# A change to a kernel

A Trainium2 kernel in Tile. Each change is traced through the code before it is run; then its result is given, and at the end why.

## The inputs

From the reference program:

~~~python
D_MODEL = 1024
BATCH = 1
SEQ = 512
DEPTH = 1
ATT_HEADS = 8
ATT_KV_HEADS = 2
ATT_HEAD_DIM = 128
ATT_GROUP = ATT_HEADS // ATT_KV_HEADS
ROPE_THETA = 500000.0
ROPE_FRACTION = 4
IDX_HEADS = 4
IDX_DIM = 64
TOPK_MAX = 256
Q_BLOCK = 128
SSM_EXPAND = 2
SSM_D_INNER = SSM_EXPAND * D_MODEL
SSM_HEAD_DIM = 64
SSM_HEADS = SSM_D_INNER // SSM_HEAD_DIM
SSM_GROUPS = 4
SSM_STATE = 128
SSM_CONV = 4
SSM_CHUNK = 128
N_BRANCHES = 2
EPS = 1e-6
ATT_Q_DIM = ATT_HEADS * ATT_HEAD_DIM
ATT_KV_DIM = ATT_KV_HEADS * ATT_HEAD_DIM
ATT_ROT_DIM = ATT_HEAD_DIM // ROPE_FRACTION
IDX_ROT_DIM = IDX_DIM // ROPE_FRACTION
SSM_CONV_DIM = SSM_D_INNER + 2 * SSM_GROUPS * SSM_STATE
IN_SPLITS = (ATT_Q_DIM, ATT_KV_DIM, ATT_KV_DIM, ATT_Q_DIM, IDX_HEADS * IDX_DIM, IDX_DIM, IDX_HEADS,
             SSM_D_INNER, SSM_CONV_DIM, SSM_HEADS, N_BRANCHES * D_MODEL)
IN_DIM = sum(IN_SPLITS)
CHUNK = 64
ATTN_HEAD_DIM = 64
ATTN_WIDTH = D_MODEL // 2
ATTN_HEADS = ATTN_WIDTH // ATTN_HEAD_DIM
def setup_inputs(seed=0):
    out = dict(first_inputs(seed))
    for name, value in second_inputs(seed + 1).items():
        if name != "x":
            out[name + "_2"] = value
    return out
def setup_inputs(seed=0):
    import zlib
    import numpy as np
    out = dict(_drawn_inputs(seed))
    spreads = {}
    factors = {'ada_b': 5.642,
     'q_norm_g': 8.0,
     'k_norm_g': 8.0,
     'idx_k_ln_g': 8.0,
     'idx_k_ln_b': 8.0,
     'conv_b': 8.0,
     'd_skip': 4.357,
     'ssm_norm_g': 2.681,
     'norm1_gain_2': 7.149,
     'attn_q_gain_2': 8.0,
     'attn_k_gain_2': 8.0,
     'attn_out_gain_2': 64.0,
     'dn_a_log_2': 3.39,
     'dn_out_gain_2': 22.613,
     'norm2_gain_2': 38.056,
     'peer_query_gain_2': 36.248,
     'attn_rel_bias_2': 4.335}
    for name, (base, spread) in spreads.items():
        noise = np.random.default_rng([zlib.crc32(name.encode()), seed]).standard_normal(out[name].shape)
        drawn = base * np.exp(spread * noise) if base else spread * noise
        out[name] = jnp.asarray(drawn.astype(out[name].dtype))
    for name, factor in factors.items():
        out[name] = (out[name] * factor).astype(out[name].dtype)
    return out
~~~

## The kernel

This version passes the check below. Parts that the changes do not touch are left out, as marked.

~~~python
from contextlib import ExitStack
import numpy as np
import concourse.bass as bass
import concourse.tile as tile
from concourse import mybir
F32 = mybir.dt.float32
F32R = mybir.dt.float32r
F16 = mybir.dt.float16
I32 = mybir.dt.int32
I16 = mybir.dt.int16
U32 = mybir.dt.uint32
AF = mybir.ActivationFunctionType
OP = mybir.AluOpType
AX = mybir.AxisListType
PSUM = bass.MemoryType.PSUM
DRAM = bass.MemoryType.DRAM
P = 128
T = 512
NT = 4
EPS = 1e-6
class Kernel:
# ... lines 22 to 27 left out
    def t(self, pool, shape, dt=F32, tag=None, bufs=None):
        self.n += 1
        kw = {}
        if bufs is not None:
            kw["bufs"] = bufs
        return pool.tile(shape, dt, tag=tag, name=f"{tag}_{self.n}", **kw)
# ... lines 34 to 37 left out
    def split(self, src, hi, lo, scale=None, eng=None):
        nc = self.nc
        eng = eng or nc.vector
# ... lines 41 to 46 left out
    def wload(self, src, eng=None):
        n = 1
        for s in src.shape[1:]:
            n *= s
        raw = self.t(self.wp, [P, 1024], F32, "wr", 4)[:, :n]
        hi = self.t(self.wp, [P, 1024], F32R, "wh", 3)[:, :n]
        lo = self.t(self.wp, [P, 1024], F32R, "wl", 3)[:, :n]
        self.nc.sync.dma_start(raw, src.rearrange("p a b -> p (a b)"))
        self.split(raw, hi, lo, eng=eng)
        b = src.shape[2]
        return hi.rearrange("p (a b) -> p a b", b=b), lo.rearrange("p (a b) -> p a b", b=b)
    def mm3(self, ps, ah, al, bh, bl, first, last):
        mm = self.nc.tensor.matmul
        mm(ps, ah, bh, start=first, stop=False)
        mm(ps, ah, bl, start=False, stop=False)
        self.mm = mm(ps, al, bh, start=False, stop=last)
    def gemm_t(self, src, kb, rhs, ps=None, eng=None):
        if ps is None:
            ps = self.t(self.pg, [P, T], F32, "g")
        for k0 in range(0, kb, 8):
            wh, wl = self.wload(src[:, k0:k0 + 8, :], eng)
            for k in range(8):
# ... lines 69 to 75 stand in the diff
            for t in range(NT):
                for k in range(2):
                    hh, hl = rhs[k0 + k]
                    tt = slice(t * P, t * P + P)
                    f, l = k0 + k == 0, k0 + k == 7
                    mm = self.nc.tensor.matmul
# ... lines 82 to 87 stand in the diff
        if narrow:
            r = []
            for x in parts:
                p = self.t(self.pa, [P, T], F32, "a")[:, :NT]
                for t in range(NT):
                    nc.tensor.matmul(p[:, t:t + 1], x[:, t * P:t * P + P], self.ones[:, 0:1], start=True, stop=True)
                r.append(p)
            return r
        p = self.t(self.pa, [P, T], F32, "a")
# ... lines 97 to 104 left out
    def rstd_bcast(self, pool, ss, scale, tag, narrow=False, mid=None):
        nc = self.nc
        ss = self.colsum(pool, tag, ss, narrow)
        sh = [P, NT, P]
# ... lines 109 to 118 left out
        ss = ss if isinstance(ss, list) else [ss]
        n = ss[0].shape[1]
        v = self.t(pool, [P, n], F32, tag + "_v")
        nc.vector.tensor_scalar(v, ss[0], scale, EPS, op0=OP.mult, op1=OP.add)
# ... lines 123 to 125 left out
        nc.gpsimd.tensor_tensor(r, v, self.mhalf.to_broadcast([P, n]), op=OP.pow)
# ... lines 127 to 131 left out
        self.ones = c("ones", [P, P])
        nc.vector.memset(self.ones, 1.0)
        self.ident = c("ident", [P, P])
        nc.gpsimd.affine_select(self.ident, self.ones, [[-1, P]], OP.is_equal, 0.0, base=0, channel_multiplier=1)
        self.tri = c("tri", [P, P])
        nc.gpsimd.affine_select(self.tri, self.ones, [[1, P]], OP.is_ge, 0.0, base=0, channel_multiplier=-1)
# ... lines 138 to 141 left out
        self.count = c("count", [P, P], F16)
        nc.gpsimd.iota(self.count, [[1, P]], base=0, channel_multiplier=0, allow_small_or_imprecise_dtypes=True)
        self.mhalf = c("mhalf", [P, 1])
# ... lines 145 to 150 left out
        nc.scalar.activation(s, c, AF.Tanh, scale=0.5)
# ... lines 152 to 159 left out
    def sq_add(self, pool, tag, x, k, n, bufs=2, acc=None, one=False):
        nc = self.nc
        if k == 0:
            self.sqa = self.t(pool, [P, T], F32, *(acc or (tag + "a", 1)))
            nc.scalar.activation(self.sqa, x, AF.Square)
            return
        sq = self.t(pool, [P, T], F32, tag, bufs)
        nc.scalar.activation(sq, x, AF.Square)
        if k < n - 1 or one:
            nc.gpsimd.tensor_add(self.sqa, self.sqa, sq)
        if k == n - 1:
            self.ss = [self.sqa] if one else [self.sqa, sq]
# ... lines 172 to 193 stand in the diff
            cp = st.enter_context(tc.tile_pool(name="cp", bufs=1))
            self.cp = cp
            self.wp = st.enter_context(tc.tile_pool(name="wp", bufs=3))
            self.pgst = ExitStack()
            self.pg = self.pgst.enter_context(tc.tile_pool(name="pg", bufs=4, space=PSUM))
            self.pa = self.pgst.enter_context(tc.tile_pool(name="pa", bufs=4, space=PSUM))
# ... lines 200 to 204 left out
    def layer1(self, st0):
        tc, nc, I = self.tc, self.nc, self.i
        cp = self.cp
        with ExitStack() as st:
            hp = st.enter_context(tc.tile_pool(name="hp", bufs=1, side="right"))
            mod = cp.tile([P, 24], F32, tag="mod1", name="mod1")
            G1 = cp.tile([P, 8], F32, tag="G1", name="G1")
            hs = [(self.t(hp, [P, T], F32R, f"hh{k}"), self.t(hp, [P, T], F32R, f"hl{k}")) for k in range(8)]
            with ExitStack() as s0:
                p0 = s0.enter_context(tc.tile_pool(name="p0", bufs=1))
                sc = self.silu_c(p0, "c_b")
                acc = p0.tile([P, 16], F32, tag="acc", name="acc1")
                xs = []
                for k in range(8):
                    x = self.t(p0, [P, T], F32, f"x{k}")
                    nc.sync.dma_start(x, I["xT"][:, k, :])
                    xs.append(x)
                ab = self.load(p0, "ada_b", [P, 24])
                ng = self.load(p0, "norm_g", [P, 8])
                self.ws = []
                def pre(k):
                    if k in (1, 2, 4, 6):
                        k0 = 2 * len(self.ws)
# ... lines 228 to 235 stand in the diff
                for k in range(8):
                    sq = self.t(p0, [P, T], F32, "nm_sq", 4)
                    nc.scalar.activation(sq, xs[k], AF.Square)
                    if k not in (0, 6):
                        nc.vector.tensor_add(sq, sq, sp)
                    if k in (5, 7):
                        ss.append(sq)
                    sp = sq
# ... lines 244 to 248 left out
            with ExitStack() as s1:
                self.ap = s1.enter_context(tc.tile_pool(name="at", bufs=1, reuse_waits="tile"))
                self.sp = s1.enter_context(tc.tile_pool(name="sp", bufs=1, reuse_waits="tile"))
                with tc.tile_pool(name="ap0", bufs=1, side="right", reuse_waits="tile") as self.ap0:
# ... lines 253 to 258 left out
                xs = self.ssd_x(0, hs)
                for g in range(4):
                    y = self.ssd_scan(g, xs)
                    zz = self.ssd_z(g, hs)
                    if g < 3:
                        xs = self.ssd_x(g + 1, hs)
                    self.ssd_gate(g, y, zz)
            self.est = ExitStack()
            self.ep = self.est.enter_context(tc.tile_pool(name="ep", bufs=1, reuse_waits="tile"))
# ... lines 268 to 287 left out
        src = ang
# ... lines 289 to 312 left out
    def att1_pre(self, hs):
        tc, nc, I = self.tc, self.nc, self.i
        ap, a0 = self.ap, self.ap0
        self.rope_tables(a0)
        G = nc.gpsimd
# ... lines 318 to 324 left out
        ps = self.gemm_n(I["w_idx"], 356, hs, G, self.ws)
# ... lines 326 to 353 left out
        ps = self.gemm_n(I["w_kv"], 512, hs)
# ... lines 355 to 370 left out
        sq = self.t(a0, [P, NT, 64], F32, "ln_sq")
        nc.vector.tensor_reduce(s, km, axis=AX.X, op=OP.add)
        nc.vector.tensor_scalar(s, s, -1.0 / 64, None, op0=OP.mult)
        sh = [P, NT, 64]
# ... lines 375 to 377 left out
        nc.vector.tensor_reduce(s2, sq, axis=AX.X, op=OP.add)
# ... lines 379 to 396 left out
        for hp in range(2):
# ... lines 398 to 404 left out
        for i in (1, 2, 3):
            N = P * (i + 1)
# ... lines 407 to 440 left out
        self.late = late
        self.pump(8)
    def pump(self, n):
        for _ in range(n):
            if self.bg:
                self.bg.pop(0)()
    def att1_head(self, h, hs):
# ... lines 448 to 450 left out
        nc.scalar.activation(tz, z, AF.Tanh, scale=0.5)
# ... lines 452 to 455 left out
        for i in range(NT):
            N = P * (i + 1)
# ... lines 458 to 463 left out
    def soft(self, s, N, bias, scale, o, vsb, nb=2):
# ... lines 465 to 471 left out
        nc.scalar.activation(pr, pr, AF.Exp, bias=nm, accum_out=sm)
# ... lines 473 to 502 left out
        nc.scalar.activation(e, e, AF.Exp, scale=-1.0)
# ... lines 504 to 513 left out
    def ssd_pre(self, hs):
        tc, nc, I = self.tc, self.nc, self.i
# ... lines 516 to 526 left out
        sh = [P, NT, 32]
# ... lines 528 to 536 left out
        for nm, lhs in (("ecum", self.tri), ("cdec", self.ones), ("dst", self.gt)):
            ps = self.t(self.pa, [P, T], F32, "a")[:, :P]
# ... lines 539 to 541 left out
            f[nm] = y
        self.ecum, self.cdec = f["ecum"], f["cdec"]
        self.dt2 = self.t(sp, sh, F32, "dt2")
# ... lines 545 to 551 stand in the diff
            self.pump(2)
            if b == 3:
                self.late()
# ... lines 555 to 563 left out
        sh = [P, 4, P]
# ... lines 565 to 573 left out
    def ssd_x(self, g, hs):
        xs = []
# ... lines 576 to 592 left out
    def ssd_scan(self, g, xs):
# ... lines 594 to 610 left out
        hh = slice(8 * g, 8 * g + 8)
        sh = [P, 8, 64]
        state = None
        def decays(c):
            ms = []
# ... lines 616 to 624 left out
        for c in range(NT):
            cc = slice(c * P, c * P + P)
            px = self.t(self.pa, [P, T], F32, "a")
# ... lines 628 to 630 left out
            xc = self.t(sp, sh, F32, "xc", 2)
            nc.vector.tensor_mul(xc, px3, self.dt[:, c, hh].unsqueeze(2).to_broadcast(sh))
            if c < NT - 1:
                xd = self.t(sp, sh, F32, "xd", 1)
                nc.vector.tensor_mul(xd, px3, self.dt2[:, c, hh].unsqueeze(2).to_broadcast(sh))
            ms, nx = nx, decays(c + 1) if c < NT - 1 else None
            if c > 0:
                po = self.t(self.pa, [P, T], F32, "a")
                nc.tensor.matmul(po, C[:, cc], state.rearrange("p h d -> p (h d)"), start=True, stop=True)
# ... lines 640 to 654 stand in the diff
                nc.tensor.matmul(pst, bn[:, c], xd.rearrange("p h d -> p (h d)"), start=True, stop=True)
                p3 = pst.rearrange("p (h d) -> p h d", h=8)
                ns = self.t(sp, sh, F32, "st", 2)
                if state is None:
                    nc.scalar.activation(ns, p3, AF.Copy)
                else:
                    nc.gpsimd.tensor_mul(ns, state, self.cdec[:, c, hh].unsqueeze(2).to_broadcast(sh))
# ... lines 662 to 674 left out
    def gate(self, m, hs, out):
        gp = self.gemm_t(self.i["w_g"][m], 8, hs)
        self.nc.scalar.activation(out, gp, AF.Tanh, scale=0.5)
    def out1(self, st, hs):
# ... lines 679 to 684 stand in the diff
            x = ehalf[m // 4][:, m % 4]
            self.gate(m, hs, x)
            half.append(x)
            self.pump(1 if m else 0)
        def parts(dram, n, tag):
            res = []
            for b in range(n):
                raw = self.t(op, [P, T], F32, "o_raw", 2)
                nc.sync.dma_start(raw, dram[b])
                hi = self.t(op, [P, T], F32R, f"{tag}h{b}")
                lo = self.t(op, [P, T], F32R, f"{tag}l{b}")
# ... lines 696 to 704 left out
        ms = []
        for m in range(8):
# ... lines 707 to 712 left out
            hi = self.t(op, [P, T], F32R, f"ph{m}")
            lo = self.t(op, [P, T], F32R, f"pl{m}")
# ... lines 715 to 718 left out
        ex = [self.t(self.ep, [P, 4, T], F32, f"e{j}") for j in range(2)]
        for m in range(8):
            x = self.t(op, [P, T], F32, "o_raw", 2)
            nc.sync.dma_start(x, I["xT"][:, m, :])
            ps = self.gemm_t(I["w_o"][m], 8, ms)
            y = ex[m // 4][:, m % 4]
            nc.vector.scalar_tensor_tensor(y, ps, self.gate1[:, m:m + 1], x, op0=OP.mult, op1=OP.add)
# ... lines 726 to 731 stand in the diff
        acc = cp.tile([P, 48], F32, tag="acc2", name="acc2")
        ab1 = self.load(pool, "ada_b", [P, 24])
        ab2 = self.load(pool, "ada_b2", [P, 48])
        cur = {}
        def blk(cname, wname, b, out, ab):
# ... lines 737 to 752 left out
    def layer2(self, st0):
        tc, nc, I = self.tc, self.nc, self.i
        cp, mod2 = self.cp, self.mod2
        with ExitStack() as st:
            lp = self.lp = st.enter_context(tc.tile_pool(name="lp", bufs=1, reuse_waits="tile"))
            G = self.load(lp, "norm1_g2", [P, 8])
            nc.vector.scalar_tensor_tensor(G, mod2[:, 8:16], 1.0, G, op0=OP.add, op1=OP.mult)
            with tc.tile_pool(name="hp2", bufs=1, side="right", reuse_waits="tile") as hp:
                hs = [(self.t(hp, [P, T], F32R, f"hh{k}"), self.t(hp, [P, T], F32R, f"hl{k}")) for k in range(8)]
                with tc.tile_pool(name="np2", bufs=1, reuse_waits="tile") as np2:
                    self.norm_mod(np2, self.x1, hs, G, mod2[:, 0:8], self.ss)
                sd = ExitStack()
                self.dk = sd.enter_context(tc.tile_pool(name="dk", bufs=1, reuse_waits="tile"))
                with tc.tile_pool(name="dp", bufs=1, reuse_waits="tile") as self.dp:
# ... lines 767 to 780 stand in the diff
                    zb = self.zb(hs)
                    for _ in scan:
                        next(band)
                        next(band)
                    for _ in band:
                        pass
                    next(zb)
# ... lines 788 to 795 left out
    def dn_pre(self, hs):
        nc, I, lp, dp = self.nc, self.i, self.lp, self.dp
# ... lines 798 to 801 left out
        ps = self.gemm_n(I["w_va0"], 264, hs)
# ... lines 803 to 805 left out
        sh = [P, NT, 4]
# ... lines 807 to 816 left out
        self.softplus(dp, x, sh, "sg_", g)
        nc.vector.scalar_tensor_tensor(g, g, -1.0, a[:, None, :].to_broadcast(sh), op0=OP.mult, op1=OP.mult)
        self.g_h, self.g_l = self.parts(dp, g, sh, "dng")
        f = {}
        for nm, lhs in (("egc", self.tri), ("egl", self.ones), ("kdf", self.gt)):
            p = self.t(self.pa, [P, T], F32, "a")[:, :16]
            nc.tensor.matmul(p, lhs, g.rearrange("p c h -> p (c h)"), start=True, stop=True)
            y = self.t(self.dk, sh, F32, "dn_" + nm)
# ... lines 825 to 841 stand in the diff
            sq = self.t(dp, [P, T], F32, "cv_t", 2)
            nc.scalar.activation(sq, o, AF.Square)
            pb = self.rstd_bcast(dp, [sq], 1.0, "qn")
            nc.vector.scalar_tensor_tensor(o, o, P ** -0.5 if b < 4 else 1.0, pb, op0=OP.mult, op1=OP.mult)
        for b in range(12):
            ps = self.gemm_t(I["w_qkv"][b], 8, hs)
# ... lines 848 to 853 left out
    def dn_tiles(self, tiles):
        self.dn = getattr(self, "dn", None) or [{} for _ in range(NT)]
        steps = [self.dn_tile(t) for t in tiles]
        while steps:
            steps = [s for s in steps if next(s, self) is not self]
            yield
    def dn_tile(self, t):
        nc, dp = self.nc, self.dp
        sh = [P, 4, P]
        V, G = nc.vector, nc.gpsimd
# ... lines 864 to 866 left out
        cc = slice(t * P, t * P + P)
# ... lines 868 to 883 left out
        U = self.t(dp, sh, F32, "U", 2)
# ... lines 885 to 894 left out
        yield
        pv = pt()
        for h in range(4):
            nc.tensor.transpose(pv[:, h], vT[h][:, cc], self.ident)
        vn = self.t(dp, sh, F32, "vn", 2)
# ... lines 900 to 907 stand in the diff
                nc.tensor.transpose(p[:, h], src[:, h], self.ident)
            nc.scalar.activation(dst, p, AF.Copy)
        yield
        flip(X, Y)
        for l in range(1, 7):
            Ub = self.t(dp, sh, F32, "Ub", 2)
            G.tensor_mul(Ub, U, self.lm[l][:, None, :].to_broadcast(sh))
            yield
# ... lines 916 to 951 left out
    def dn_scan(self):
        nc, bp, lp = self.nc, self.bp, self.lp
        sh = [P, 4, P]
        V, G = nc.vector, nc.gpsimd
# ... lines 956 to 960 left out
        for t in range(NT):
# ... lines 962 to 999 left out
            sq = self.t(bp, sh, F32, "sc_t", 1)
# ... lines 1001 to 1008 left out
    def dn_out(self):
        nc, bp, V, ons = self.nc, self.bp, self.nc.vector, self.ons
# ... lines 1011 to 1013 left out
        for h in range(4):
            p = self.t(self.pa, [P, T], F32, "a")
            for t in range(NT):
                nc.tensor.transpose(p[:, t * P:t * P + P], ons[t][:, h], self.ident)
            o = self.zzb[h]
# ... lines 1019 to 1028 stand in the diff
        nc.vector.tensor_scalar(gq[:, 0:1], gq[:, 0:1], 0.125, None, op0=OP.mult)
        sh = [P, 8, 64]
        self.aT = [self.t(self.ep, [P, 4, T], F32, f"e{j}") for j in range(2)]
        def trans(j, xs):
            for t in range(NT):
                p = self.t(self.pa, [P, T], F32, "a")
                for b in range(4):
                    nc.tensor.transpose(p[:, b * P:b * P + P],
                                        xs[t][:, 2 * b:2 * b + 2].rearrange("p h d -> p (h d)"), self.ident)
                nc.scalar.activation(self.aT[j][:, :, t * P:t * P + P], p.rearrange("p (b x) -> p b x", b=4), AF.Copy,
# ... lines 1039 to 1047 stand in the diff
            for t in range(NT):
                x = self.t(dp, sh, F32, "cv_u" if t % 2 else "cv_t", 2)
                nc.scalar.activation(x, ps[t].rearrange("p (h d) -> p h d", h=8), AF.Copy)
                sq = self.t(dp, sh, F32, "qn_d", 1)
                nc.vector.tensor_mul(sq, x, x)
                s = self.t(dp, [P, 8], F32, "bn_s", 2)
                nc.vector.tensor_reduce(s, sq, axis=AX.X, op=OP.add)
# ... lines 1055 to 1061 stand in the diff
        nc, I, lp, bp = self.nc, self.i, self.lp, self.bp
        qT, kT = self.aT
        self.oa = []
        for b in range(4):
            o = self.t(self.pa, [P, T], F32, "a")
            for j in range(2):
                h = 2 * b + j
                rows = slice(64 * j, 64 * j + 64)
                bias = self.t(bp, [P, T], F32, "bias", 2)
                nc.sync.dma_start(bias, I["rel_bias"][h])
                nc.gpsimd.memset(bias[0:64, 448:512], -1e30)
                for i in range(NT):
                    N = P * (i + 1)
# ... lines 1075 to 1087 left out
    def pair(self, pool, x, th, tl, bufs=1):
        hi, lo = self.t(pool, [P, T], F32R, th, bufs), self.t(pool, [P, T], F32R, tl, bufs)
        self.split(x, hi, lo)
        return hi, lo
    def out2(self, parts):
        nc, I = self.nc, self.i
        with self.tc.tile_pool(name="o2", bufs=1, side="right", reuse_waits="tile") as op:
# ... lines 1095 to 1097 left out
            for m in range(8):
# ... lines 1099 to 1103 left out
                self.x2.append(y)
                self.sq_add(op, "x2s", y, m, 8)
                self.pump(4)
    def peer(self, st):
        tc, nc, I = self.tc, self.nc, self.i
        cp = self.cp
# ... lines 1110 to 1117 stand in the diff
        pp = self.pp = st.enter_context(tc.tile_pool(name="pp", bufs=1, side="right", reuse_waits="tile"))
        hs = self.h2 = [(self.t(pp, [P, T], F32R, f"hh{k}"), self.t(pp, [P, T], F32R, f"hl{k}")) for k in range(8)]
        h2n = self.h2n = self.t(pp, [P, 1024], F32, "h2n")
        x2n_d = self.dr.tile([NT, P, 1024], F32, tag="x2n_d", name="x2n_d")
        g2r = self.g2r = self.t(pp, [P, 1024], F32, "g2r")
        with tc.tile_pool(name="np3", bufs=1, reuse_waits="tile") as np3:
            G = self.load(np3, "norm2_g2", [P, 8])
            nc.vector.scalar_tensor_tensor(G, mod2[:, 32:40], 1.0, G, op0=OP.add, op1=OP.mult)
            self.x2n_d = x2n_d
            def mid():
                for t in range(2):
                    self.x2_rows(np3, t)
# ... lines 1130 to 1136 left out
        with tc.tile_pool(name="pr", bufs=6, space=PSUM, reuse_waits="tile") as pr:
            self.pr = pr
            with tc.tile_pool(name="rt", bufs=1, side="right", reuse_waits="tile") as rt:
# ... lines 1140 to 1142 left out
            with tc.tile_pool(name="gb", bufs=1, side="right", reuse_waits="tile") as gb:
                self.g_build(gb)
                self.fill(L0, None)
        with tc.tile_pool(name="pu", bufs=6, space=PSUM, reuse_waits="tile") as pu, \
                tc.tile_pool(name="up", bufs=1, side="right", reuse_waits="tile") as up:
# ... lines 1148 to 1195 left out
    def routing(self, rt):
        nc, I, pp, pr = self.nc, self.i, self.pp, self.pr
        V, G = nc.vector, nc.gpsimd
        hs = self.h2
        qg = self.load(rt, "peer_q_g", [P, 2])
        keys = []
        for j in range(2):
            k = self.load(rt, f"peer_k{j}", [P, P])
            V.tensor_scalar(k, k, qg[:, j:j + 1], None, op0=OP.mult)
            keys.append(k)
# ... lines 1206 to 1221 stand in the diff
                hi, lo = hs[k + j]
                x = self.t(rt, [P, P], F32, "h2x", 2)
# ... lines 1224 to 1229 stand in the diff
        vvs = [self.t(rt, [P, 8, 2, 16], F32, f"vv{t}") for t in range(NT)]
        iis = [self.t(rt, [P, 8, 2, 16], U32, f"ii{t}") for t in range(NT)]
        qT, ready = [], []
        def best(t, hp):
            tt = slice(t * P, t * P + P)
            ps = self.t(pr, [P, T], F32, "a", 5).rearrange("p (a n) -> p a n", a=4)
            s = self.t(rt, [P, 4, P], F32, "sc", 2)
            for j in range(2):
                h = 2 * hp + j
                for k in range(2):
                    nc.tensor.matmul(ps[:, 2 * j + k], qT[2 * h + k][:, tt], keys[k], start=True, stop=True)
                nc.scalar.activation(s[:, 2 * j:2 * j + 2], ps[:, 2 * j:2 * j + 2], AF.Copy, scale=rq[:, t, h:h + 1])
            for j in range(4):
                h, k = 2 * hp + j // 2, j % 2
                v, i = vvs[t][:, h, k], iis[t][:, h, k]
                V.max(v[:, 0:8], s[:, j])
                V.max_index(i[:, 0:8], v[:, 0:8], s[:, j])
# ... lines 1247 to 1252 stand in the diff
            nc.scalar.activation(q, ps, AF.Copy)
            sq = self.t(rt, [P, T], F32, "psq", 2)
            nc.scalar.activation(sq, ps, AF.Square)
            qT.append(q)
            if ready:
                best(*ready.pop(0))
            if b == 0:
                self.rows(rt)
            if b in (1, 2):
# ... lines 1262 to 1279 stand in the diff
            cand = self.t(rt, [P, 8, 50], F32, "cand", 1)
            off = 0
            for a in range(9):
                n = 16 // (a + 1) if a < 8 else 8
                o = slice(off, off + n)
# ... lines 1285 to 1289 left out
            ts = self.t(rt, [P, 8, 16], F32, "ts", 1)
            pi_ = self.t(rt, [P, 8, 16], U32, "pi", 1)
            for h in range(8):
                c = cand[:, h]
                V.max(ts[:, h, 0:8], c)
                V.max_index(pi_[:, h, 0:8], ts[:, h, 0:8], c)
# ... lines 1296 to 1327 stand in the diff
            for m in (8, 4, 2):
                V.tensor_tensor(eq[:, :, :m], eq[:, :, :m], eq[:, :, m:2 * m], op=OP.add)
            f1 = self.t(rt, [P, 2, P], F32, "f1", 1)
            e5 = eq.rearrange("p (h k) c s -> p h k c s", k=2)
            for k in range(2):
                self.pace = V.tensor_tensor(f1[:, k].rearrange(hk, h=8), e5[:, :, k, 0], e5[:, :, k, 1], op=OP.add)
            if t != 3:
                self.gstep(2)
            self.route_end(rt, t, e, f1)
        for t in order:
# ... lines 1338 to 1344 stand in the diff
        V = nc.vector
        sh = [P, 8, 16]
        sm = self.t(rt, [P, 8], F32, "gs", 1)
        V.tensor_reduce(sm, e, axis=AX.X, op=OP.add)
        V.reciprocal(sm, sm)
        if t == 3:
            V.scalar_tensor_tensor(f1[:, 0], f1[:, 0], 128.0, f1[:, 1], op0=OP.mult, op1=OP.add)
            self.idx = self.t(pp, [P, P], U32, "idx")
# ... lines 1353 to 1362 stand in the diff
        nc.tensor.transpose(p[:, 2 * P:3 * P], e.rearrange("p h k -> p (h k)"), self.ident)
        i12 = self.t(pp, [P, 2, P], F16, f"i12_{t}")
        nc.scalar.activation(i12, p[:, :2 * P].rearrange("p (a b) -> p a b", a=2), AF.Copy)
        g = self.t(rt, [P, P], F32, "gf", 1)
        nc.scalar.activation(g, p[:, 2 * P:3 * P], AF.Copy, scale=32768.0)
        gh = self.t(pp, [P, P], F16, f"gT{t}")
        V.tensor_copy(gh, g)
        gl = self.t(pp, [P, P], F16, f"gl{t}")
# ... lines 1371 to 1393 left out
    def g_build(self, gb):
# ... lines 1395 to 1397 left out
        sh = [P, NB // 2, P, 2]
        io = self.t(gb, [P, P, 2], F16, "io", 1)
        V = nc.vector
# ... lines 1401 to 1403 left out
        for c in range(self.ND // CH):
            stage = self.t(gb, [P, P, CH], F32, "stage", 2)
            t = c * CH // P
            for j0 in range(0, CH, NB):
# ... lines 1408 to 1418 left out
                for q in range(NB // 4):
# ... lines 1420 to 1425 left out
                    nc.scalar.activation(stage[:, :, tok:tok + 4], p.rearrange("p j n -> p n j"), AF.Copy,
                                         scale=1.0 / 32768)
            for q in range(0, P, 64):
                nc.scalar.dma_start(self.g_d[c, :, q:q + 64], stage[:, q:q + 64])
    def fill(self, x, eng):
        self.fillw += x
        while self.fillw >= 1.0:
            self.fillw -= 1.0
            b = self.nd
# ... lines 1435 to 1450 stand in the diff
        nc.scalar.activation(a, ps, AF.Gelu)
        return a
    def up_block(self, b, a):
        nc, up, ND = self.nc, self.up, self.ND
        if a is None:
            a = self.t(up, [P, ND], F32, "ar", 3)
            nc.sync.dma_start(a, self.act_d[b])
        nc_ = ND // self.CH
# ... lines 1459 to 1464 left out
        hi = self.t(up, [P, ND], F32R, "gh", 3)
        lo = self.t(up, [P, ND], F32R, "gl", 3)
# ... lines 1467 to 1469 left out
    def up_mm(self, parts, acc, t, first, last):
        hi, lo, uh, ul = parts
# ... lines 1472 to 1474 left out
    def gather_steps(self):
        nc, tc, pp, I = self.nc, self.tc, self.pp, self.i
        act = self.t(pp, [P, P], F32, "gact", 1)
        w = self.t(pp, [P, P], F32, "gw", 1)
        acc = self.gacc = self.t(pp, [P, 1024], F32, "gacc", 1)
# ... lines 1480 to 1508 left out
def host_layout(inp):
# ... lines 1510 to 1514 left out
    def wt(w):
        K, N = w.shape
# ... lines 1517 to 1529 left out
    q, k, v, za, qi, ki, wi, zs, xbc, dt, gl = s
# ... lines 1531 to 1586 left out
~~~

## The check

Each version is built for the chip and then run in the instruction-level simulator with its race detector on. The run must end, and the outputs must be finite and agree with the reference within bounds. A version can fail by a data race, a semaphore race, a deadlock, NaN or inf, wrong values, a read of memory that it has not written, or a refusal by the build. The simulator fills memory that was never written with NaN and refuses most reads of bytes that still belong to an earlier tile. Tile gives a tile its slot at its first write; tiles of one tag take their slots in the order in which the code first writes them, while other ready work may be reordered; a deadlock over slots is found when the kernel is built.

## Change 1, to the kernel above

~~~diff
--- before.py
+++ after.py
@@ -69,7 +69,7 @@
                 rh, rl = rhs[k0 + k]
                 self.mm3(ps, wh[:, k], wl[:, k], rh, rl, k0 + k == 0, k0 + k == kb - 1)
         return ps
-    def gemm_n(self, src, n, rhs, eng=None, ws=()):
+    def gemm_n(self, src, n, rhs, eng=None, ws=(), mid=None):
         pss = [self.t(self.pg, [P, T], F32, "g")[:, :n] for _ in range(NT)]
         for k0 in range(0, 8, 2):
             wh, wl = ws[k0 // 2] if k0 // 2 < len(ws) else self.wload(src[:, k0:k0 + 2, :], eng)
@@ -82,6 +82,8 @@
                     mm(pss[t], hh[:, tt], wh[:, k], start=f, stop=False)
                     mm(pss[t], hh[:, tt], wl[:, k], start=False, stop=False)
                     mm(pss[t], hl[:, tt], wh[:, k], start=False, stop=l)
+                if mid and t % 2:
+                    mid()
         return pss
     def colsum(self, pool, tag, parts, narrow):
         nc = self.nc
@@ -172,22 +174,14 @@
     def norm_mod(self, pool, xs, hs, G, shift, ss, pre=None, mid=None):
         nc = self.nc
         r = self.rstd_bcast(pool, ss, 1.0 / 1024, "nm", pre is None, mid)
-        if pre is not None:
-            rp, r = r, self.t(pool, [P, T], F32, "nm_r")
-            nc.scalar.activation(r, rp, AF.Copy)
         for k in range(8):
             y = self.t(pool, [P, T], F32, "nm_y", 3)
             hi, lo = hs[k]
             if pre is not None:
-                nc.gpsimd.tensor_mul(y, xs[k], r)
                 pre(k)
-                nc.scalar.activation(y, y, AF.Identity, bias=shift[:, k:k + 1], scale=G[:, k:k + 1])
-                nc.scalar.activation(hi, y, AF.Copy)
-                (nc.gpsimd if k >= 6 else nc.vector).tensor_sub(lo, y, hi.bitcast(F32))
-            else:
-                nc.vector.scalar_tensor_tensor(y, xs[k], G[:, k:k + 1], r, op0=OP.mult, op1=OP.mult)
-                nc.scalar.activation(hi, y, AF.Identity, bias=shift[:, k:k + 1])
-                nc.vector.scalar_tensor_tensor(lo, y, shift[:, k:k + 1], hi.bitcast(F32), op0=OP.add, op1=OP.subtract)
+            nc.vector.scalar_tensor_tensor(y, xs[k], G[:, k:k + 1], r, op0=OP.mult, op1=OP.mult)
+            nc.scalar.activation(hi, y, AF.Identity, bias=shift[:, k:k + 1])
+            nc.vector.scalar_tensor_tensor(lo, y, shift[:, k:k + 1], hi.bitcast(F32), op0=OP.add, op1=OP.subtract)
     def run(self):
         tc, nc = self.tc, self.nc
         with ExitStack() as st:
@@ -228,8 +222,8 @@
                         self.ws.append(self.wload(I["w_idx"][:, k0:k0 + 2, :]))
                     self.mod_block(p0, sc, "ada_w", 8 + k, acc)
                     self.mod_block(p0, sc, "ada_w", k, acc)
-                    nc.vector.tensor_add(mod[:, k:k + 1], acc[:, k:k + 1], ab[:, k:k + 1])
-                    nc.vector.tensor_add(mod[:, 8 + k:9 + k], acc[:, 8 + k:9 + k], ab[:, 8 + k:9 + k])
+                    two = [v[:, :16].rearrange("p (a b) -> p a b", a=2)[:, :, k] for v in (mod, acc, ab)]
+                    nc.vector.tensor_add(*two)
                     nc.vector.scalar_tensor_tensor(G1[:, k:k + 1], mod[:, 8 + k:9 + k], 1.0, ng[:, k:k + 1],
                                                    op0=OP.add, op1=OP.mult)
                 ss = []
@@ -545,7 +539,7 @@
         nc.vector.tensor_mul(self.dt2, f["dst"], dt)
         self.bc = []
         for b in range(8):
-            ps = self.gemm_t(I["w_x"][16 + b], 8, hs, eng=nc.gpsimd if b >= 2 else None)
+            ps = self.gemm_t(I["w_x"][16 + b], 8, hs, eng=nc.gpsimd)
             o = self.t(sp, [P, T], F32, f"bc{b}")
             self.conv(sp, ps, cw[:, 16 + b], cb[:, 16 + b:17 + b], o)
             self.bc.append(o)
@@ -640,15 +634,17 @@
                 yo = self.t(sp, sh, F32, "yo", 1)
                 nc.vector.tensor_mul(yo, po.rearrange("p (h d) -> p h d", h=8),
                                      self.ecum[:, c, hh].unsqueeze(2).to_broadcast(sh))
+                pyo = self.t(self.pa, [P, T], F32, "a")
                 yof = yo.rearrange("p h d -> p (h d)")
+                for b in range(4):
+                    nc.tensor.transpose(pyo[:, b * P:b * P + P], yof[:, b * P:b * P + P], self.ident)
+                nc.vector.tensor_add(y[:, :, cc], y[:, :, cc], pyo.rearrange("p (b l) -> p b l", b=4))
             py = self.t(self.pa, [P, T], F32, "a")
             for b in range(4):
                 yb = py[:, b * P:b * P + P]
                 for j in range(2):
                     h = 2 * b + j
-                    nc.tensor.matmul(yb[64 * j:64 * j + 64], xc[:, h], ms[h // 4][:, h % 4], start=True, stop=c == 0)
-                if c > 0:
-                    nc.tensor.matmul(yb, yof[:, b * P:b * P + P], self.ident, start=False, stop=True)
+                    nc.tensor.matmul(yb[64 * j:64 * j + 64], xc[:, h], ms[h // 4][:, h % 4], start=True, stop=True)
             nc.vector.tensor_add(y[:, :, cc], y[:, :, cc], py.rearrange("p (b l) -> p b l", b=4))
             if c < NT - 1:
                 pst = self.t(self.pa, [P, T], F32, "a")
@@ -679,6 +675,7 @@
         tc, nc, I = self.tc, self.nc, self.i
         op = st.enter_context(tc.tile_pool(name="op", bufs=1, reuse_waits="tile"))
         self.mod_rest(op)
+        self.level_masks()
         half = []
         ehalf = [self.t(self.ep, [P, 4, T], F32, f"e{j}") for j in range(2)]
         for m in range(8):
@@ -726,6 +723,19 @@
             nc.sync.dma_start(self.x1_d[m], y)
             self.x1.append(y)
             self.sq_add(op, "o_mg", y, m, 8)
+    def level_masks(self):
+        nc = self.nc
+        self.lm = []
+        for l in range(7):
+            b = 1 << l
+            m = self.t(self.ep, [P, P], F16, f"lm{l}")
+            nc.gpsimd.memset(m, 0.0)
+            mv = m.rearrange("p (n two x) -> p n two x", two=2, x=b)[:, :, 1, :]
+            n = P // (2 * b)
+            on = self.ones[:, :64].rearrange("p (n x) -> p n x", n=n)
+            nc.gpsimd.affine_select(mv, on, [[-2 * b, n], [0, b]], OP.is_ge, 0.0, base=0, channel_multiplier=1)
+            nc.gpsimd.affine_select(mv, mv, [[2 * b, n], [0, b]], OP.is_ge, 0.0, base=b - 1, channel_multiplier=-1)
+            self.lm.append(m)
     def mod_rest(self, pool):
         nc, cp = self.nc, self.cp
         mod2 = self.mod2 = cp.tile([P, 48], F32, tag="mod2", name="mod2")
@@ -767,14 +777,16 @@
                     self.dn_pre(hs)
                     for _ in self.dn_tiles([0, 1]):
                         pass
-                    pre, tiles = self.band_pre(hs), self.dn_tiles([2, 3])
-                    for n in (3, 6):
-                        next(pre)
-                        for _ in range(n):
-                            next(tiles)
-                    for g in (pre, tiles):
-                        for _ in g:
-                            pass
+                    tiles = self.dn_tiles([2, 3])
+                    self.owed = 0.0
+                    def mid(n):
+                        self.owed += n
+                        while self.owed >= 1.0:
+                            self.owed -= 1.0
+                            next(tiles, None)
+                    self.band_pre(hs, mid)
+                    for _ in tiles:
+                        pass
                 with tc.tile_pool(name="bp", bufs=1, side="right", reuse_waits="tile") as bp:
                     self.bp = self.ap = bp
                     scan, band = self.dn_scan(), self.band()
@@ -825,17 +837,6 @@
             nc.scalar.activation(y, p.rearrange("p (c h) -> p c h", c=NT), AF.Exp)
             f[nm] = y
         self.egc, self.egl, self.kdf = f["egc"], f["egl"], f["kdf"]
-        self.lm = []
-        for l in range(7):
-            b = 1 << l
-            m = self.t(dp, [P, P], F16, f"lm{l}")
-            nc.vector.memset(m, 0.0)
-            mv = m.rearrange("p (n two x) -> p n two x", two=2, x=b)[:, :, 1, :]
-            n = P // (2 * b)
-            on = self.ones[:, :64].rearrange("p (n x) -> p n x", n=n)
-            nc.gpsimd.affine_select(mv, on, [[-2 * b, n], [0, b]], OP.is_ge, 0.0, base=0, channel_multiplier=1)
-            nc.gpsimd.affine_select(mv, mv, [[2 * b, n], [0, b]], OP.is_ge, 0.0, base=b - 1, channel_multiplier=-1)
-            self.lm.append(m)
         self.qkv = []
         def unit(b):
             o = self.qkv[b]
@@ -900,8 +901,9 @@
         nc.scalar.activation(vn, pv, AF.Copy)
         Y = self.t(dp, sh, F32, "Y", 2)
         X = self.t(dp, sh, F32, "X", 2)
-        G.tensor_mul(Y, U, self.lm[0][:, None, :].to_broadcast(sh))
-        G.tensor_sub(Y, self.ident[:, None, :].to_broadcast(sh), Y)
+        E0 = V if t < 2 else G
+        E0.tensor_mul(Y, U, self.lm[0][:, None, :].to_broadcast(sh))
+        E0.tensor_sub(Y, self.ident[:, None, :].to_broadcast(sh), Y)
         def flip(dst, src):
             p = pt()
             for h in range(4):
@@ -1019,10 +1021,10 @@
             V.scalar_tensor_tensor(o, p, gn, o, op0=OP.mult, op1=OP.mult)
             self.ob.append(o)
             yield
-    def band_pre(self, hs):
+    def band_pre(self, hs, mid):
         nc, I, lp, dp = self.nc, self.i, self.lp, self.dp
         G = nc.gpsimd
-        ps = self.gemm_n(I["w_va1"], 256, hs)
+        ps = self.gemm_n(I["w_va1"], 256, hs, mid=lambda: mid(0.5))
         for t in range(NT):
             nc.scalar.activation(self.va[:, t, 256:], ps[t], AF.Copy)
         gq = self.load(dp, "attn_qk_g", [P, 2])
@@ -1039,9 +1041,7 @@
                                      scale=gq[:, j:j + 1])
         xs = None
         for j, w in enumerate(("w_qa", "w_ka")):
-            if j:
-                yield
-            ps = self.gemm_n(I[w], 512, hs)
+            ps = self.gemm_n(I[w], 512, hs, mid=lambda: mid(0.9))
             if j:
                 trans(0, xs)
             xs = []
@@ -1055,7 +1055,6 @@
                 r = self.rstd_small(dp, s, 1.0 / 64, "bn")
                 nc.vector.tensor_mul(x, x, r.unsqueeze(2).to_broadcast(sh))
                 xs.append(x)
-        yield
         with self.tc.issue_after(self.mm.ins):
             trans(1, xs)
     def band(self):
@@ -1110,8 +1109,9 @@
         mod2 = self.mod2
         ND = self.ND = 384
         self.CH = 32
-        L0 = self.L0 = 80
+        L0 = self.L0 = 88
         self.nd = 0
+        self.ahead, self.wd = 0, []
         self.held, self.room = {}, []
         self.fillw = self.gw = 0.0
         self.act_d = self.dr.tile([L0, P, ND], F32, tag="act_d", name="act_d")
@@ -1206,16 +1206,14 @@
         iota16 = self.t(rt, [P, 16, 16], F16, "iota16")
         G.iota(iota16, [[1, 16], [0, 16]], base=0, channel_multiplier=0, allow_small_or_imprecise_dtypes=True)
         first = self.t(rt, [P, 8, P], F16, "first")
-        count = self.t(rt, [P, 8, P], F16, "count")
+        minus = self.t(rt, [P, 9, P], F16, "minus")
         off = 0
         for j in range(8):
             n = 16 // (j + 1)
             off += n
             G.memset(first[:, j], float(off))
-            G.memset(count[:, j], float(n))
-        sel = self.t(rt, [P, 8, 8], F32, "sel")
-        G.affine_select(sel, self.ones[:, :64].rearrange("p (a b) -> p a b", a=8), [[1, 8], [-1, 8]],
-                        OP.is_equal, 0.0, base=0, channel_multiplier=0)
+            G.memset(minus[:, j], -float(n))
+        G.memset(minus[:, 8], -1.0)
         def h2_rows(k):
             p = self.t(pr, [P, T], F32, "a", 5)
             for j in range(4):
@@ -1224,6 +1222,7 @@
                 nc.vector.tensor_add(x, hi.bitcast(F32)[:, self.ND:], lo.bitcast(F32)[:, self.ND:])
                 nc.tensor.transpose(p[:, j * P:j * P + P], x, self.ident)
             nc.scalar.activation(self.h2n[:, k * P:k * P + T], p, AF.Copy)
+        self.i1T, self.i2T, self.gT, self.gl = [], [], [], []
         order = (3, 0, 1, 2)
         ss = self.t(pr, [P, T], F32, "ss", 1)[:, :32].rearrange("p (t h) -> p t h", t=NT)
         rq = self.t(rt, [P, NT, 8], F32, "rq")
@@ -1247,6 +1246,15 @@
                 V.match_replace(s[:, j], v[:, 0:8], s[:, j], -3.0e38)
                 V.max(v[:, 8:16], s[:, j])
                 self.pace = V.max_index(i[:, 8:16], v[:, 8:16], s[:, j])
+        def sums(h, sq):
+            for t in range(NT):
+                nc.tensor.matmul(ss[:, t, h:h + 1], sq[:, t * P:t * P + P], self.ones[:, 0:1], start=True, stop=True)
+            if h % 2:
+                hh = slice(h - 1, h + 1)
+                v = self.t(rt, [P, NT, 2], F32, "rq_v", 2)
+                V.tensor_scalar(v, ss[:, :, hh], 1.0 / 256, EPS, op0=OP.mult, op1=OP.add)
+                G.tensor_tensor(rq[:, :, hh], v, self.mhalf.unsqueeze(2).to_broadcast([P, NT, 2]), op=OP.pow)
+                ready.extend((t, h // 2) for t in order)
         for b in range(16):
             ps = self.gemm_t(I["w_pq"][b], 8, hs, self.t(self.pd, [P, T], F32, "g"), G)
             q = self.t(rt, [P, T], F32, f"qT{b}")
@@ -1262,18 +1270,13 @@
                 h2_rows(4 * b - 4)
             if b % 2:
                 V.tensor_add(sq, sq, sp)
-                for t in range(NT):
-                    nc.tensor.matmul(ss[:, t, b // 2:b // 2 + 1], sq[:, t * P:t * P + P], self.ones[:, 0:1],
-                                     start=True, stop=True)
+                late = sq
+            elif b:
+                sums(b // 2 - 1, late)
             sp = sq
-            if b % 4 == 3:
-                hp = b // 4
-                v = self.t(rt, [P, NT, 2], F32, "rq_v", 2)
-                V.tensor_scalar(v, ss[:, :, 2 * hp:2 * hp + 2], 1.0 / 256, EPS, op0=OP.mult, op1=OP.add)
-                G.tensor_tensor(rq[:, :, 2 * hp:2 * hp + 2], v, self.mhalf.unsqueeze(2).to_broadcast([P, NT, 2]),
-                                op=OP.pow)
-                ready += [(t, hp) for t in order]
-        self.i1T, self.i2T, self.gT, self.gl = [], [], [], []
+        sums(7, late)
+        while len(ready) > NT:
+            best(*ready.pop(0))
         def choose(t, vv, ii):
             iif = self.t(rt, [P, 256, 2], F16, "iif", 1)
             V.tensor_copy(iif, ii.rearrange("p h k n -> p (h k n)").unsqueeze(2).to_broadcast([P, 256, 2]))
@@ -1296,32 +1299,31 @@
                 V.match_replace(c, ts[:, h, 0:8], c, -3.0e38)
                 V.max(ts[:, h, 8:16], c)
                 V.max_index(pi_[:, h, 8:16], ts[:, h, 8:16], c)
-            pf = self.t(rt, [P, P], F16, "pf", 1)
+            tm = self.t(rt, [P, 2, 10, P], F16, "tm", 1)
+            pf = tm[:, 1, 9]
             V.tensor_copy(pf, pi_.rearrange("p h k -> p (h k)"))
+            V.memset(tm[:, 0, 9], 0.0)
             e = self.t(rt, [P, 8, 16], F32, "ge", 2)
             V.tensor_sub(e, ts, ts[:, :, 0:1].to_broadcast([P, 8, 16]))
             self.fill(2, G)
             sh = [P, 8, P]
-            ge = self.t(rt, [P, 2, 8, P], F16, "ge2", 1)
-            V.tensor_tensor(ge[:, 0], pf[:, None, :].to_broadcast(sh), first, op=OP.is_ge)
-            V.tensor_tensor(ge[:, 1], ge[:, 0], count, op=OP.mult)
-            for m in (4, 2, 1):
-                V.tensor_tensor(ge[:, :, :m], ge[:, :, :m], ge[:, :, m:2 * m], op=OP.add)
+            V.tensor_tensor(tm[:, 0, :8], pf[:, None, :].to_broadcast(sh), first, op=OP.is_ge)
+            V.tensor_scalar(tm[:, 0, 8], pf, -42.0, 0.0, op0=OP.add, op1=OP.max)
+            V.tensor_tensor(tm[:, 1, :9], tm[:, 0, :9], minus, op=OP.mult)
+            V.tensor_tensor(tm[:, :, 0:5], tm[:, :, 0:5], tm[:, :, 5:10], op=OP.add)
+            V.tensor_tensor(tm[:, :, 0:2], tm[:, :, 0:2], tm[:, :, 3:5], op=OP.add)
+            V.tensor_tensor(tm[:, :, 0], tm[:, :, 0], tm[:, :, 2], op=OP.add)
             ab = self.t(rt, [P, 8, 2, 16], F16, "ab", 1)
-            x = self.t(rt, [P, P], F16, "px", 1)
-            V.tensor_scalar(x, pf, -42.0, 0.0, op0=OP.add, op1=OP.max)
-            V.tensor_tensor(ge[:, 0, 0], ge[:, 0, 0], x, op=OP.add)
-            V.tensor_tensor(ge[:, 1, 0], ge[:, 1, 0], x, op=OP.add)
+            two = [tm[:, :, j].rearrange("p k (h n) -> p k h n", h=8) for j in range(2)]
+            V.tensor_tensor(ab.rearrange("p h k n -> p k h n"), two[0], two[1], op=OP.add)
             hk = "p (h k) -> p h k"
-            V.tensor_copy(ab[:, :, 0], ge[:, 0, 0].rearrange(hk, h=8))
-            V.tensor_tensor(ab[:, :, 1], pf.rearrange(hk, h=8), ge[:, 1, 0].rearrange(hk, h=8), op=OP.subtract)
             sh = [P, 16, 16, 16]
             eq = self.t(rt, sh, F16, "eq", 1)
             self.pace = V.tensor_tensor(eq, ab.rearrange("p h k n -> p (h k) n").unsqueeze(2).to_broadcast(sh),
                                         iota16[:, None].to_broadcast(sh), op=OP.is_equal)
             if t != 3:
                 self.gstep(2)
-            self.fill(2, G)
+            self.fill(3, G)
             nc.scalar.activation(e, e, AF.Exp)
             e4 = eq.rearrange("p q c (s two) -> p (q c) s two", two=2)
             V.tensor_tensor(e4, e4, iif.unsqueeze(2).to_broadcast([P, 256, 8, 2]), op=OP.mult)
@@ -1338,7 +1340,7 @@
             best(*ready.pop(0))
             if t != 3:
                 self.gstep(2)
-            self.fill(1.5, G)
+            self.fill(2, G)
             choose(t, vvs[t], iis[t])
     def route_end(self, rt, t, e, f1):
         nc, pp, pr = self.nc, self.pp, self.pr
@@ -1353,10 +1355,10 @@
             V.tensor_copy(self.idx, f1[:, 0])
             self.gate_g = self.t(pp, [P, P], F32, "gate_g")
             V.tensor_mul(self.gate_g.rearrange("p (h k) -> p h k", h=8), e, sm.unsqueeze(2).to_broadcast(sh))
-            self.fill(3, nc.gpsimd)
+            self.fill(3.5, nc.gpsimd)
             return
         V.tensor_mul(e, e, sm.unsqueeze(2).to_broadcast(sh))
-        self.fill(3, nc.gpsimd)
+        self.fill(3.5, nc.gpsimd)
         p = self.t(pr, [P, T], F32, "a", 5)
         nc.tensor.transpose(p[:, 0:P], f1[:, 0], self.ident)
         nc.tensor.transpose(p[:, P:2 * P], f1[:, 1], self.ident)
@@ -1435,16 +1437,19 @@
             if b < self.L0:
                 self.nd += 1
                 if self.room:
-                    self.held[b] = self.down(b, self.room.pop(0), eng)
+                    self.held[b] = self.down(b, self.room.pop(0), eng, 2)
                 else:
-                    self.nc.sync.dma_start(self.act_d[b], self.down(b, self.t(self.pp, [P, self.ND], F32, "act", 3), eng))
+                    self.nc.sync.dma_start(self.act_d[b], self.down(b, self.t(self.pp, [P, self.ND], F32, "act", 3), eng, 2))
     def make_room(self, st, name, n):
         pool = st.enter_context(self.tc.tile_pool(name=name, bufs=1, reuse_waits="tile"))
         self.room += [self.t(pool, [P, self.ND], F32, f"{name}{j}") for j in range(n)]
-    def down(self, b, a, eng=None):
+    def down(self, b, a, eng=None, ahead=0):
         nc, ND = self.nc, self.ND
         ps = self.t(self.pd, [P, T], F32, "g")[:, :ND]
-        wh, wl = self.wload(self.i["w_dn"][b], eng)
+        while self.ahead <= min(b + ahead, P - 1):
+            self.wd.append(self.wload(self.i["w_dn"][self.ahead], eng))
+            self.ahead += 1
+        wh, wl = self.wd.pop(0)
         for k in range(8):
             hi, lo = self.h2[k]
             self.mm3(ps, wh[:, k], wl[:, k], hi[:, :ND], lo[:, :ND], k == 0, k == 7)
~~~

### Trace

1. The diff, in order.
- `gemm_n`: a `mid` callback after odd `t`, while four `g` banks are open.
- `norm_mod`: both paths use the fused form; tag `nm_r` goes.
- `pre`: two column adds become one strided add over `mod`, `acc`, `ab`.
- `ssd_pre`: all eight weight splits go to GpSimd.
- `ssd_scan`: `yo` is transposed into a new `a` tile `pyo` and added separately.
- `level_masks`: `lm0..lm6` move from `dp` to `ep`.
- Layer 2: `band_pre` is a plain function, driving `tiles` through `mid`.
- `E0`: VectorE for tiles 0 and 1.
- `peer`: `L0` 88, `ahead`, `wd`.
- `routing`: `minus`, `tm`, `sums`, `late`; `count`, `sel`, `ge2`, `px` go. Fill amounts rise.
- `down`: weights are loaded up to two blocks early.

2. `norm_mod`. Can `scalar_tensor_tensor(y, xs[k], G[:, k:k+1], r)` take the wide `r`? The same wide result feeds `scalar_tensor_tensor(o, o, ..., pb, ...)` in `dn_pre`. If `r` is in PSUM it is one PSUM tensor beside SBUF `xs[k]`; the Trainium skill's PSUM page allows VectorE at most one PSUM tensor input. `pre(k)` still precedes the reads of `G[:, k]` and `shift[:, k]`, at k = 0 as at 7. `hi` = round(y + shift), and `lo` = (y + shift) - hi. If `r` is an `a` tile it now stays live to k = 7, leaving three of four banks. Nothing printed inside the loop needs more than three; the body of `mod_block` is left out.

3. The strided add. `v[:, :16]` split with a = 2 gives b = 8, and `[:, :, k]` selects columns k and 8+k. For k = 0 these are 0 and 8, for k = 3 they are 3 and 11, for k = 7 they are 7 and 15. `acc` has 16 columns, the others 24. Both `mod_block` calls come first. The operand order is out, in, in. The GpSimd splits touch only SBUF `raw`, `hi`, `lo`, a form b >= 2 already ran.

4. `ssd_scan`. At c = 0 the `pyo` branch is skipped. At c = 1 and c = 3 all 512 columns of `pyo` are written by four fp32 transposes before the add reads them. Is that the old term? The old `matmul(yb, yof[block], ident)` gave yof.T, which the transpose gives too. Does `start=True` in `py` destroy a neighbour? The b = 1 start clears bits over the bank for its quadrants, but data stays, and now nothing accumulates afterwards. `po` frees after `yo`, and `pyo` after its add. `y[:, :, cc]` was already a read-modify-write at every c, so its initial value exists.

5. Masks. `self.lm` is written in `out1`, before `layer2`. Is `ep` still open when `dn_tile` reads it? `band_pre` allocates `self.aT` from `self.ep` while the tiles run, so yes. Tags `lm{l}` differ from `e0`, `e1`. Each mask is 128 x 2 = 256 bytes, 1792 in all; `dp` loses what `ep` gains, while the `op` and `bp` phases carry 1792 more. Their totals cannot be formed from printed lines. For l = 6, b = 64, n = 1, and `ones[:, :64]` becomes [P,1,64], matching `mv`. `E0` on VectorE reads fp32 `U` and an F16 mask in SBUF, which is legal.

6. `mid`. Calls per `gemm_n`: four `k0` trips times t = 1 and 3, so 8. Credit: 8 x 0.5 = 4 steps for `w_va1`, then 7.2 and 7.2, a total of 18.4. `next(tiles, None)` tolerates exhaustion and the final loop drains the rest. Does the lambda call itself? Its `mid` is `band_pre`'s parameter, not `gemm_n`'s. Could a step stall on a bank while four `g` tiles are open? The GEMM's matmuls need only `hs` and weights, not the step's tiles, so they finish and release. Accumulation stays in each tile's own bank. `xs` holds two `cv_t` and two `cv_u` across the steps, as before the change at the old yield. `issue_after(self.mm.ins)` points at an instruction already traced, so its edge alone closes no cycle.

7. `sums`. Even b >= 2 runs `sums(b // 2 - 1, late)`. At b = 2, h = 0; at b = 4, h = 1 and four pairs join `ready`. `best` pops at b = 5..8, then 9..12, then 13..15, three of the third four. `sums(7, late)` brings 1 + 4 = 5; the while loop pops one, leaving four for `for t in order`. Is `qT` long enough? hp = 3 reads up to `qT[15]`, after the loop. `psq` has two slots: at even b the new `sq` takes the slot of the old `sp`, released by the add, while `late` holds the other; `sums` releases it before the odd tile needs it.

8. `tm`. Entries 0..7 of row 0 are comparisons, 8 is x = max(pf-42, 0), 9 is zero; row 1 is the negated products, with `pf` in 9. Does the fold count every entry once? 0:5 += 5:10, then 0:2 += 3:5, then 0 += 2, then 0 + 1: all ten. Hand run: pf = 0 gives a = 0, b = 0. pf = 20 passes only 16: a = 1, b = 20 - 16 = 4. pf = 49 passes all eight and x = 7: a = 15, b = 49 - 42 - 7 = 0. F16 holds these integers exactly. The slice `[:, 1, :9]` spares `pf`. Shapes at the end are [P,2,8,16] on all three operands. Bytes: old 2048+256+4096+256+256 = 6912, new 2304+5120 = 7424, growth 512.

9. `down`. `wh` and `wl` have 3 slots. At b = 0 blocks 0, 1, 2 load, filling all three; block 0 pops and its matmuls release a slot. At b = 1 block 3 takes it. At b = 87 block 89 loads, and `wd` is left with 88 and 89. Does the query GEMM deadlock? `routing`'s printed fills lie in `choose` and after it, and even with two pairs held each GEMM needs one slot at a time. `wr` has four.

10. The update phase enters with 88 and 89 held. Is one slot enough there? `down(88)` with `ahead=0` loads nothing and pops; after 89 the old load-then-use resumes, with `min(..., P - 1)` capping at 127. An update block's weights, if they come through `wload`, can use the third slot, since their matmuls do not need a later weight tile. The order of `down` calls there is left out; popping requires ascending b, which is how `fill` advances `nd`. `act_d` is sized by the new `L0`, so block 87 is in bounds.

11. Weighing. No fault appears in printed lines. The riskiest new access is the weight pair held across other users of the three-slot tags; `wh, wl = self.wd.pop(0)` followed at once by its matmuls closes it, since at most two pairs stay held. The residual risk is space in the phases beside `ep` and the hidden update loop. The forecast is that this version passes.

Verdict before the run: it passes the check (chance of passing: 79 in 100).

### Result

The version passed the check. It also gave the right result on a Trainium2 chip.

## Why change 1 passed

A near version read memory that it had not written, or went out of bounds:

~~~text
RuntimeError: Attempt to read data for sbuf tensor vv3_2607_10849 (id: 2070) accessed memory that's potentially conflicting with
  - qkv2_1716_7542 (line 33, 
~~~

From that version to this one:

~~~diff
--- before.py
+++ after.py
@@ -1276,4 +1276,6 @@
             sp = sq
         sums(7, late)
+        while len(ready) > NT:
+            best(*ready.pop(0))
         def choose(t, vv, ii):
             iif = self.t(rt, [P, 256, 2], F16, "iif", 1)
~~~

The place most easily broken is the order of `best` before `choose`. `sums` queues four pairs at b = 4, 8 and 12, each after that trip's `if ready:` test. The pops run at b = 5..8, 9..12 and 13..15, so (2, 2) is left over. `sums(7, late)` adds (3, 3), (0, 3), (1, 3), (2, 3), making five entries.

`while len(ready) > NT:` runs `best` on (2, 2). The four left match `order = (3, 0, 1, 2)`, so each trip of the last loop fills heads 6 and 7 of tile t just before `choose(t, vvs[t], iis[t])`.

Without those two lines, the first trip pops (2, 2) and then calls `choose` for t = 3. `vv3` then holds only heads 0 to 5. The near version's message names `vv3` and bytes that conflict with `qkv2`, an earlier tile. The bytes are likely those of heads 6 and 7; the message gives no offsets. The rule is the check's own: most reads of bytes that still belong to an earlier tile are refused. The count comes from the code.

The old code queued at b = 3, 7, 11 and 15 and popped four between each, so exactly four were left and no drain was needed. Queueing one trip later created the extra entry.

The trace in hindsight. Step 7 decided it: its count of 1 + 4 = 5 and one drained pair is right. It stopped at the number, without matching the remaining pairs to `order` or naming the write of `vv3` before `choose`. The last step ranked the held weight pairs as riskiest, while the near run failed at the queue. Steps 2, 5, 6 and 10 rested partly on left-out lines: the body of `mod_block`, the pool totals, the tags inside `dn_tile` and the update loop. The pass settles these doubts for the build and the simulator, and the stated chip result shows right output there.

To carry over. When the trip at which work is queued moves against a loop that pops one entry per trip, recount the entries left at the end and check that each consumer's own entry is run before it reads, here (t, 3) before `choose(t, ...)`.
